# A change to a kernel

A Trainium2 kernel in raw Bass. Each change is traced through the code before it is run; then its result is given, and at the end why.

## The inputs

From the reference program:

~~~python
D_MODEL = 1024
BATCH = 1
SEQ = 256
DEPTH = 2
CHUNK = 64
CONV_CH = 512
CONV_WIDTH = 3
GLA_HEADS = 4
GLA_DK = 64
GLA_DV = 128
GLA_KW = GLA_HEADS * GLA_DK
GLA_VW = GLA_HEADS * GLA_DV
GATE_RANK = 16
GATE_NORMALIZER = 16.0
GATE_LOG_MIN = -1.0
MIX_WIDTH = CONV_CH + GLA_VW
IN_WIDTH = 3 * CONV_CH + 2 * GLA_KW + 2 * GLA_VW + GATE_RANK
IN_SPLITS = (
    CONV_CH,
    2 * CONV_CH,
    3 * CONV_CH,
    3 * CONV_CH + GLA_KW,
    3 * CONV_CH + 2 * GLA_KW,
    3 * CONV_CH + 2 * GLA_KW + GLA_VW,
    3 * CONV_CH + 2 * GLA_KW + 2 * GLA_VW,
)
D_FF = 2816
N_EXPERTS = 8
TOP_K = 2
D_FF_EXPERT = 2816
N_DENSE = (DEPTH + 1) // 2
N_MOE = DEPTH // 2
DEEPNORM_ALPHA = (2.0 * DEPTH) ** 0.25
DEEPNORM_BETA = (8.0 * DEPTH) ** -0.25
LN_EPS = 1e-5
RMS_EPS = 1e-6
N_A = DEPTH // 2
N_B = DEPTH - N_A
PLE_DIM = 256
FOX_HEADS = 16
FOX_HEAD_DIM = D_MODEL // FOX_HEADS
FOX_IN = 3 * D_MODEL + FOX_HEADS
FOX_GATE_BIAS = 3.0
MLA_HEADS = 16
QK_NOPE_DIM = 128
BLOCK_Q = 128
def setup_inputs(seed=0):
    out = dict(first_inputs(seed))
    for name, value in second_inputs(seed + 1).items():
        if name != "x":
            out[name + "_2"] = value
    return out
def setup_inputs(seed=0):
    import zlib
    import numpy as np
    out = dict(_drawn_inputs(seed))
    spreads = {}
    factors = {'gk_b': 8.0,
     'gla_norm_w': 5.828,
     'ple_b_gate_2': 8.0,
     'fox_b_f_2': 44.576,
     'mla_q_norm_2': 8.0,
     'kv_norm_2': 8.0}
    for name, (base, spread) in spreads.items():
        noise = np.random.default_rng([zlib.crc32(name.encode()), seed]).standard_normal(out[name].shape)
        drawn = base * np.exp(spread * noise) if base else spread * noise
        out[name] = __import__('jax').numpy.asarray(drawn.astype(out[name].dtype))
    for name, factor in factors.items():
        out[name] = (out[name] * factor).astype(out[name].dtype)
    return out
~~~

## The kernel

This version passes the check below. Parts that the changes do not touch are left out, as marked.

~~~python
from contextlib import ExitStack
from functools import partial
import numpy as np
import concourse.bass as bass
from concourse import mybir
F32 = mybir.dt.float32
F32R = mybir.dt.float32r
U32 = mybir.dt.uint32
ALU = mybir.AluOpType
ACT = mybir.ActivationFunctionType
AX = mybir.AxisListType
P = 128
S = 256
T = S // P
D = 1024
KD = D // P
# ... lines 17 to 21 left out
DV = 128
CHUNK = 64
KW = HEADS * DK
# ... lines 25 to 33 left out
FU = 256
# ... lines 35 to 41 left out
MLA_H = 16
NOPE = 128
ROPE = 64
VH = 128
QLORA = 384
KVLORA = 256
THETA = 10000.0
MASKED = -1e30
RW = 2
RD = 2
WSLOT = 4096
# ... lines 53 to 90 left out
HEAD_GROUPS = [(0, range(4 * m, 4 * m + 4)) for m in range(4)] + [(1, range(2 * m, 2 * m + 2)) for m in range(8)]
GROUPS = len(HEAD_GROUPS)
# ... lines 93 to 121 left out
    half = ROPE // 2
# ... lines 123 to 128 left out
class Tally:
    DELTA = {
# ... lines 131 to 133 left out
        "tr8": dict(tg=4),
        "gla": dict(g=12, w=6, dve=2, pool=2, lo=24, lin=18),
        "out1": dict(w=2, acc=2, lo=8, lin=4),
        "out2": dict(w=4, acc=2, lo=16, lin=12),
        "ln": dict(dve=2, pool=2, free=1, src=2, ln=1),
        "trs8": dict(tg=4, act=4),
        "trs16": dict(tg=8, act=8),
        "ffn": dict(g=2 * NU, tg=NU + 1, w=NU, d=NU, act=3 * NU + 1, lo=6 * NU),
        "moe": dict(lo=PAIR * PAIRS),
# ... lines 143 to 149 stand in the diff
        self.g = self.tg = self.w = self.d = self.act = self.dve = 0
        self.pool = self.acc = self.free = self.src = self.ln = self.lo = self.lin = 0
    def after(self, kind):
        new = Tally()
        e = self.DELTA[kind]
        new.g, new.tg = self.g + e.get("g", 0), self.tg + e.get("tg", 0)
        new.w, new.d = self.w + e.get("w", 0), self.d + e.get("d", 0)
        new.act, new.dve = self.act + e.get("act", 0), self.dve + e.get("dve", 0)
        new.pool, new.acc = self.pool + e.get("pool", 0), self.acc + e.get("acc", 0)
        new.free, new.src = self.free + e.get("free", 0), self.src + e.get("src", 0)
# ... lines 160 to 162 left out
def stages():
    plan = [("start", 0), ("ada", 0)]
# ... lines 165 to 179 left out
def build(nc, I, out):
    plan = stages()
# ... lines 182 to 200 left out
    with ExitStack() as ctx:
        def sb(name, cols, dt=F32, rows=P):
            return ctx.enter_context(nc.sbuf_tensor(name, [rows, cols], dt))
        def sem(name):
            return ctx.enter_context(nc.semaphore(name))
        G = ctx.enter_context(nc.psum_tensor("G", [P, 2, 512], F32))
        TB = ctx.enter_context(nc.psum_tensor("TB", [P, 2, 512], F32))
        A = ctx.enter_context(nc.psum_tensor("A", [P, 4, 512], F32))
        wide = [sb(f"wide{i}", WSLOT) for i in range(RW)]
# ... lines 210 to 214 left out
        sg = sb("silu_gate", T * FU)
        hbuf = sb("hidden", 2 * T * FU)
# ... lines 217 to 229 left out
        BIG = 2 * 4096
# ... lines 231 to 235 left out
        uh = split_tensor("u_hi", KD * S, arena_at)
# ... lines 237 to 255 left out
        yh = split_tensor("y_hi", 2 * KD * S, arena_at)
        yl = split_tensor("y_lo", 2 * KD * S, arena_at + 4 * BIG)
        def C(name):
            a, b = CONST_COLS[name]
            return con[:, a:b]
        ident, ones = C("ident"), C("ones")
        def area(at, *shape):
            size = 1
            for s in shape:
                size *= s
            v = arena[:, at:at + size]
            if len(shape) == 2:
                v = v.rearrange("p (a b) -> p a b", a=shape[0])
            if len(shape) == 3:
                v = v.rearrange("p (a b c) -> p a b c", a=shape[0], b=shape[1])
            return v
        uT = area(0, 16, S)
        src = area(4096, T, D)
# ... lines 274 to 293 left out
        cqT = area(2048, 3, S)
        ckvT = area(BIG + 15360, 2, S)
        krT = area(BIG + 15872, S)
        moe_sum = area(BIG, T, D)
        qnT = area(BIG, MLA_H, S)
        knT = area(BIG + 4096, MLA_H, S)
        vtok = area(BIG + 8192, T, 2 * D)
        qrT = area(BIG + 12288, MLA_H // 2, S)
        cq = area(BIG, T, QLORA)
        ckv = area(BIG, T, KVLORA)
# ... lines 304 to 310 stand in the diff
        krz = area(3072, 2, S)
        ncT = area(BIG + 14336, S)
        fls = area(BIG + 14624, T, FOX_H)
        flt = area(BIG + 14656, T, FOX_H)
        qnw = area(BIG + 14688, QLORA)
        kvnw = area(BIG + 15072, KVLORA)
        bfrow = area(BIG + 15328, FOX_H)
        gt = area(BIG, T, D)
        bgate = area(BIG + 2048, D)
# ... lines 320 to 328 left out
        rstd = small[:, 36:44].rearrange("p (t h) -> p t h", t=T)
        ssq = small[:, 44:52].rearrange("p (t h) -> p t h", t=T)
# ... lines 331 to 334 left out
        nmax = small[:, 76:78]
# ... lines 336 to 350 left out
        g_done = sem("g_done")
        g_read = sem("g_read")
# ... lines 353 to 355 left out
        acc_free = sem("acc_free")
        down_used = sem("down_used")
        act_ready = sem("act_ready")
        dve_ready = sem("dve_ready")
# ... lines 360 to 363 left out
        wide_full = [sem(f"wide_full{i}") for i in range(RW)]
        wide_full2 = [sem(f"wide_full2_{i}") for i in range(RW)]
        down_full = [sem(f"down_full{i}") for i in range(RD)]
        s_con = sem("con_loaded")
        s_x = sem("x_loaded")
        s_c = sem("c_loaded")
        s_rout = sem("router_loaded")
        s_ada = [sem(f"ada_bias{row}_loaded") for row in range(6)]
# ... lines 372 to 377 stand in the diff
        gla_low_lo = sem("gla_low_lo_ready")
        gla_low = sem("gla_low_product")
        gla_low_T = sem("gla_low_read")
        gla_logit = sem("gla_logits")
        gla_log = sem("gla_log_terms_ready")
# ... lines 383 to 433 left out
        max_ready = sem("max_ready")
# ... lines 435 to 486 left out
        def flat(ap):
            return {2: lambda a: a, 3: lambda a: a.rearrange("p a b -> p (a b)")}[len(ap.shape)](ap)
# ... lines 489 to 496 left out
        def _(sp):
# ... lines 498 to 506 left out
            def fill(view_k, kt, cols, freed_by):
                w = state_w["w"]
                dst = wide[w % RW][:, 0:kt * cols].rearrange("p (k c) -> p k c", k=kt)
                cut = (kt + 1) // 2
                wait_slot(0)
                sp.dma_start(dst[:, 0:cut], view_k[:, 0:cut]).then_inc(wide_full[w % RW], 16)
                wait_slot()
                sp.dma_start(dst[:, cut:kt], view_k[:, cut:kt]).then_inc(wide_full2[w % RW], 16)
                released.append(freed_by)
                state_w["w"] = w + 1
            def kview(w_ap):
                return w_ap.rearrange("(k p) c -> p k c", p=P)
# ... lines 519 to 560 left out
            for kind, arg, n, _ in steps:
# ... lines 562 to 607 left out
                elif kind == "moe":
                    gates, ups, dns = I["moe_w_gate"][0], I["moe_w_up"][0], I["moe_w_down"][0]
                    sp.wait_ge(ada_used, ADA_ROWS * DEPTH)
                    def load_piece(p, at):
                        what, e, u, q = PIECES[at]
                        dst, full, j, ring = raw_piece(n, at)
# ... lines 614 to 616 left out
                        if what == "down":
                            row = u * WCOLS + q * P
                            sp.dma_start(dst, dns[2 * p + e, row:row + P, :]).then_inc(full, 16)
# ... lines 620 to 624 left out
                        else:
                            part = (gates if what == "gate" else ups)[2 * p + e]
                            sp.dma_start(dst.rearrange("p (k f) -> p k f", k=2),
                                         kview(part)[:, 2 * q:2 * q + 2, u * WCOLS:(u + 1) * WCOLS]).then_inc(full, 16)
# ... lines 629 to 638 left out
                    for half in range(2):
                        released[half - RW] = (lo_ready, n.lo + (PAIRS - 1) * PAIR + UP_PIECES[84 + 4 * half - 1] + 1)
                elif kind == "kvdown":
                    fill(kview(I["kv_w_down_2"]), KD, KVLORA + ROPE, (g_done, n.g + 2))
                elif kind == "fox":
                    v = kview(I["fox_w_in_2"][0])
                    for c in range(6):
# ... lines 646 to 659 stand in the diff
                        fill(v[:, :, c * 512:(c + 1) * 512], KD, 512, (lo_ready, n.lo + 4 * c + 4))
                    fill(kview(I["ple_w_proj_2"][arg]), 2, D, (acc_done, n.acc + 2))
            for t in range(T):
                sp.wait_ge(src_ready, tallies[-1].src - T + t + 1)
                sp.dma_start(out[0, t * P:(t + 1) * P, :], x[:, t, :]).then_inc(s_out, 16)
            sp.wait_ge(s_out, 16 * T)
        @block.tensor
        def _(pe):
            def open_g(g):
                if not isinstance(g, int) or g >= 2:
                    pe.wait_ge(g_read, g - 1)
# ... lines 671 to 673 left out
            def wide_ready(w):
                pe.wait_ge(wide_full[w % RW], NEED_WIDE * (w // RW + 1))
                pe.wait_ge(wide_full2[w % RW], NEED_WIDE * (w // RW + 1))
            def slot(w, kt, cols):
                return wide[w % RW][:, 0:kt * cols].rearrange("p (k c) -> p k c", k=kt)
            def mm(o, lhsT, rhs, start, stop):
                return nc.tensor.matmul(o, lhsT, rhs, start=start, stop=stop, skip_group_check=True)
            def tok(t):
                return slice(t * P, (t + 1) * P)
            def project(g, t, aT, kt, rhs_of, cols):
                open_g(g)
                for k in range(kt):
                    last = mm(G[:, g % 2, 0:cols], aT[:, k, tok(t)], rhs_of(k), k == 0, k == kt - 1)
                return last.then_inc(g_done, 1)
            def project_T(g, lhs_of, aT, kt):
                open_g(g)
                for k in range(kt):
                    last = mm(G[:, g % 2, 0:S], lhs_of(k), aT[:, k, :], k == 0, k == kt - 1)
                return last.then_inc(g_done, 1)
# ... lines 693 to 697 left out
            def attention(n, g0, tg0, act0, scores_of, vcols):
                filled = [j for j, _, _ in bank_filled(vcols)]
                for i in range(GROUPS + 3):
                    if i < GROUPS:
                        t, heads = HEAD_GROUPS[i]
                        cols = P * (t + 1)
                        pe.wait_ge(g_read, g0 + max(0, i - 1))
                        for k, h in enumerate(heads):
                            last = scores_of(G[:, (g0 + i) % 2, k * cols:(k + 1) * cols], t, h)
                        last.then_inc(g_done, 1)
                    if 2 <= i < GROUPS + 2:
                        j = i - 2
                        pe.wait_ge(act_ready, act0 + j + 1)
                        transposes(tg0 + j, [probs[:, j % PROBS, tok(b)] for b in range(4)])
                    if i >= 3:
                        j = i - 3
                        t, heads = HEAD_GROUPS[j]
                        pe.wait_ge(t_evac, tg0 + j + 1)
                        if j == 0:
                            pe.wait_ge(acc_free, n.free)
                        if vcols == VH and t:
                            pe.wait_ge(acc_free, n.free + heads[0] // 4 + 1)
                        for k, h in enumerate(heads):
                            if vcols == VH:
                                o = A[:, h // 4, (h % 4) * VH:(h % 4 + 1) * VH]
                                v = vtok
                            else:
                                o = A[:, 2 * t + h // 8, (h % 8) * FOX_D:(h % 8 + 1) * FOX_D]
                                v = fv
                            for b in range(t + 1):
                                last = mm(o, pbT[:, j % 2, k * (t + 1) + b, :], v[:, b, h * vcols:(h + 1) * vcols],
                                          b == 0, b == t)
                        if j in filled:
                            last.then_inc(acc_done, 1)
# ... lines 732 to 1138 left out
            def ada_spread_rows(group, banks, js=range(4)):
                pe.wait_ge(ada_rows_ready, group + 1)
                for j in js:
                    if len(banks) == 1:
                        pe.wait_ge(ada_read, 4 * group + j)
                    elif group or j >= 2:
# ... lines 1145 to 1150 stand in the diff
                    pe.wait_ge(g_read, n.g) if n.g else None
                    if arg == 0:
                        pe.wait_ge(s_c, 16)
                        pe.wait_ge(one_ready, 1)
                        for k in range(KD):
                            last = mm(TB[:, 0, k:k + 1], c_row[:, tok(k)], one, True, True)
                        last.then_inc(c_turned, 1)
                        pe.wait_ge(cond_ready, 1)
                    for k in range(KD):
                        if k in GROUP_0_WIDE:
                            h = GROUP_0_WIDE.index(k)
                            w = n.w + h // 2
                            pe.wait_ge((wide_full, wide_full2)[h % 2][w % RW], NEED_WIDE * (w // RW + 1))
                            ada_product(wide[w % RW][:, h % 2 * ADA_COLS:(h % 2 + 1) * ADA_COLS], k, G[:, 0, :])
                        else:
                            ada_mini(arg, GROUP_0_DOWN.index(k), k, G[:, 0, :])
# ... lines 1167 to 1172 stand in the diff
                            transposes(n.tg + 2 * t + j, [x[:, t, tok(4 * j + k)] for k in range(4)])
                elif kind in ("trs8", "trs16"):
                    pe.wait_ge(t_evac, n.tg)
                    groups = 4 if kind == "trs16" else 2
                    view = x if arg == "x" else (src if kind == "trs8" else src2)
                    first = n.src - (2 if before == "mod" and index in tied else 1)
                    second_half = None
                    if before == "gla":
                        layer = plan[index - 1][1]
                        pe.wait_ge(g_read, n.g - 2)
# ... lines 1183 to 1185 left out
                        for t in range(T):
                            pe.wait_ge(g_read, n.g - 1 + t)
# ... lines 1188 to 1196 left out
                    for t in range(T):
                        pe.wait_ge(src_ready, n.src if t else first)
                        for j in range(groups):
                            transposes(n.tg + groups * t + j, [view[:, t, tok(4 * j + k)] for k in range(4)])
                elif kind == "gla":
# ... lines 1202 to 1223 left out
                    def running_sums(t):
# ... lines 1225 to 1228 left out
                        mm(bank[:, KW:2 * KW], C("suffix"), gk[:, t, :], True, True).then_inc(gla_cum, 1)
# ... lines 1230 to 1344 left out
                elif kind == "router":
# ... lines 1346 to 1352 left out
                    last.then_inc(g_done, 1)
                    pe.wait_ge(g_read, n.g + 1)
# ... lines 1355 to 1357 left out
                    last.then_inc(g_done, 1)
                    pe.wait_ge(dve_ready, n.dve + 2)
                    for t in range(T):
# ... lines 1361 to 1367 left out
                        last.then_inc(g_done, 1)
                elif kind == "kvdown":
                    pe.wait_ge(t_evac, n.tg)
                    wide_ready(n.w)
                    wv = slot(n.w, KD, KVLORA + ROPE)
                    for t in range(T):
                        project(n.g + t, t, uT, KD, lambda k: wv[:, k, :], KVLORA + ROPE)
                    pe.wait_ge(dve_ready, n.dve + 3)
                    transposes(n.tg, [ckv[:, t, tok(k)] for k in range(2) for t in range(T)])
                    transposes(n.tg + 1, [krd[:, t, :] for t in range(T)])
                elif kind == "fox":
# ... lines 1379 to 1383 left out
                    for t in range(T):
# ... lines 1385 to 1390 left out
                        last.then_inc(g_done, 1)
                    pe.wait_ge(dve_ready, n.dve + 2)
                    pe.wait_ge(g_read, n.g + 12)
                    for t in range(T):
                        o = TB[0:FOX_H, n.tg % 2, tok(t)]
                        last = mm(o, fls[:, t, :], C("tri"), True, t == 0)
                        if t:
                            last = mm(o, fls[:, 0, :], ones, False, True)
                    last.then_inc(t_done, 1)
                    pe.wait_ge(t_evac, n.tg + 1)
                    pe.wait_ge(g_read, n.g + 14)
                    def fox_scores(o, t, h):
                        mm(o, fqT[:, h // 2, tok(t)], fkz[:, h, 0:P * (t + 1)], True, False)
                        return mm(o, ident[:, h:h + 1].to_broadcast([P, P]), ncT[:, 0:P * (t + 1)], False, True)
# ... lines 1405 to 1448 stand in the diff
                    pe.wait_ge(g_read, n.g + 4)
                    transposes(n.tg, [ptok[:, t, tok(k)] for k in range(2) for t in range(T)])
                    pe.wait_ge(t_evac, n.tg + 1)
                    pe.wait_ge(acc_free, n.free)
                    wide_ready(n.w + 2)
                    wv = slot(n.w + 2, 2, D)
# ... lines 1455 to 1461 left out
        def _(act):
            act.dma_start(c_row, I["c"]).then_inc(s_c, 16)
            act.dma_start(x, I["x"][0].rearrange("(t p) c -> p t c", p=P)).then_inc(s_x, 16)
            step = [0]
            def link(ins):
                step[0] += 1
                ins.then_inc(act_step, 1)
                act.wait_ge(act_step, step[0])
            def evac(tg, dst, cols=4 * P, rows=P, func=ACT.Copy, scale=1.0):
                act.wait_ge(t_done, tg + 1)
                nc.scalar.activation(flat(dst), TB[0:rows, tg % 2, 0:cols], func, scale=scale).then_inc(t_evac, 1)
            def log_gate(g, dst, cols):
                act.wait_ge(g_done, g + 1)
                link(nc.scalar.activation(dst, G[:, g % 2, 0:cols], ACT.Abs))
                link(nc.scalar.activation(dst, dst, ACT.Exp, scale=-1.0))
                nc.scalar.activation(dst, dst, ACT.Ln, bias=1.0).then_inc(act_ready, 1)
            def sum_squares(g, t, h, cols, junk, signal):
                ins = nc.scalar.activation(junk, G[:, g % 2, h * cols:(h + 1) * cols], ACT.Square,
                                           accum_out=ssq[:, t, h:h + 1])
                if signal:
                    ins.then_inc(act_ready, 1)
            def attention(tg0, max0):
                for i in range(GROUPS + 2):
                    if i >= 2:
                        evac(tg0 + i - 2, pbT[:, i % 2])
                    if i < GROUPS:
                        t, heads = HEAD_GROUPS[i]
                        cols = P * (t + 1)
                        act.wait_ge(max_ready, max0 + i + 1)
                        for k, h in enumerate(heads):
                            part = probs[:, i % PROBS, k * cols:(k + 1) * cols]
                            last = nc.scalar.activation(part, part, ACT.Exp, bias=amax[:, i % PROBS, k:k + 1],
                                                        accum_out=rsum[:, t, h:h + 1])
                        last.then_inc(act_ready, 1)
            def linear(n, pieces, done=None, done_of=None, ring=(l_hi[0][:, :], l_hi[1][:, :]), slots=range(6)):
                for p in pieces:
                    c, q = divmod(p, 4)
                    w = n.w + slots[c]
                    if q % 2 == 0:
                        half = wide_full2 if q else wide_full
                        act.wait_ge(half[w % RW], NEED_WIDE * (w // RW + 1))
# ... lines 1503 to 1642 left out
            def dense_rounder(n):
                return rounder(n, 0, lambda j, c: act.wait_ge(g_done, c * 2 + n.g), True)
            def run_dense(n):
                piece = dense_rounder(n)
                def silu(c, t):
                    act.wait_ge(g_done, c * 2 + (n.g + t + 1))
                    nc.scalar.activation(sgt[:, t, :], G[:, t, 0:FU], ACT.Silu).then_inc(act_ready, 1)
                def turned(j, c):
                    act.wait_ge(t_done, c + (n.tg + 1))
                    nc.scalar.activation(hth[:, :], TB[:, (n.tg + j) % 2, :], ACT.Copy).then_inc(act_ready, 1)
                def turned_tile(t):
# ... lines 1654 to 1656 left out
                    nc.scalar.activation(hth[:, :].rearrange("p (f s) -> p f s", f=2)[at],
                                         TB[:, tg % 2, :].rearrange("p (f s) -> p f s", f=2)[at], ACT.Copy) \
                        .then_inc(act_ready, 1)
                def step(j, c):
# ... lines 1661 to 1677 left out
                        turned_tile(1)
                        return
                    piece(j + 1, c + 1, 0)
                    piece(j + 1, c + 1, 1)
                    silu(c, 0)
# ... lines 1683 to 1688 stand in the diff
                    nc.scalar.activation(condT, TB[:, 0, 0:KD], ACT.Silu).then_inc(cond_ready, 1)
                elif kind == "ada":
                    gather_rows(3 * arg, G[:, 0, :])
                    act.wait_ge(s_low, 16 * (arg + 1))
                    nc.scalar.activation(low_hi[:, :], low_raw, ACT.Copy).then_inc(gla_low_hi, 1)
                elif kind in ("trs8", "trs16"):
                    next_kind, m = split_early(index)
# ... lines 1696 to 1701 left out
                    dst = (yh if kind == "trs16" else uh)[:, :].rearrange("p (k s) -> p k s", k=4 * groups)
                    for i in range(T * groups):
                        t, j = turn_order(i, groups, before)
                        act.wait_ge(t_done, n.tg + i + 1)
                        nc.scalar.activation(dst[:, 4 * j:4 * j + 4, t * P:(t + 1) * P],
                                             TB[:, (n.tg + i) % 2, :].rearrange("p (k s) -> p k s", k=4), ACT.Copy) \
                            .then_inc(act_ready, 1)
                elif kind in ("out1", "out2"):
                    chunks = 2 if kind == "out1" else 4
                    for p in range(2, 4 * chunks):
                        c, q = divmod(p, 4)
                        w = n.w + c
                        if q % 2 == 0:
                            act.wait_ge((wide_full2 if q else wide_full)[w % RW], NEED_WIDE * (w // RW + 1))
                        if c < chunks - 1:
                            act.wait_ge(lin_used, n.lin + p - 1)
                        elif q >= 2:
                            act.wait_ge(lin_used, n.lin + p - 3)
# ... lines 1720 to 1725 stand in the diff
                        nc.scalar.activation(uT[:, 4 * j:4 * j + 4, t * P:(t + 1) * P],
                                             TB[:, (n.tg + i) % 2, :].rearrange("p (k s) -> p k s", k=4), ACT.Copy) \
                            .then_inc(t_evac, 1)
                elif kind == "gla":
                    def log_terms():
# ... lines 1731 to 1740 left out
                    def squares(t):
                        act.wait_ge(gla_out, T * arg + t + 1)
                        for h in range(HEADS):
                            last = nc.scalar.activation(hT[:, t * VW + h * DV:t * VW + (h + 1) * DV], A[:, 1 - t, h * DV:(h + 1) * DV], ACT.Square,
                                                        accum_out=ssq[:, t, h:h + 1])
                        last.then_inc(gla_squares, 1)
                    act.wait_ge(gla_low, arg + 1)
                    nc.scalar.activation(glowT[0:RANK, :], A[0:RANK, 0, 0:S], ACT.Copy).then_inc(gla_low_T, 1)
                    for p in range(2, 24):
# ... lines 1750 to 1758 left out
                        if p == 9:
                            for bank, dst in enumerate((gqT, gkT)):
                                act.wait_ge(gla_turned, 2 * arg + bank + 1)
                                nc.scalar.activation(flat(dst), A[:, bank, :], ACT.Copy).then_inc(gla_turns, 1)
# ... lines 1763 to 1768 left out
                        if p == 21:
                            for t in range(T):
                                act.wait_ge(g_done, n.g + 8 + t + 1)
                                nc.scalar.activation(proj[:, t, C_G:C_G + VW], gla_bank(4, t), ACT.Silu).then_inc(gla_silu, 1)
                    gather_rows(3 * arg + 2, A[:, 3, :])
                    act.wait_ge(g_done, n.g + 12)
                    if arg == 0:
                        act.wait_ge(s_rout, 16)
                        nc.scalar.activation(rout_hi[:, :], routw[:, :], ACT.Copy).then_inc(rout_hi_ready, 1)
                elif kind == "ffn":
                    run_dense(n)
                elif kind == "moe":
                    act.wait_ge(dve_ready, n.dve)
# ... lines 1782 to 1787 left out
                elif kind == "router":
                    act.wait_ge(src_ready, n.src)
                    for t in range(T):
                        nc.scalar.activation(l_hi[t][:, :], src[:, t, :], ACT.Copy).then_inc(moe_src_hi, 1)
                    act.wait_ge(dve_ready, n.dve + 1)
                    nc.scalar.activation(e2, gap, ACT.Exp).then_inc(act_ready, 1)
                elif kind == "kvdown":
                    for t in range(T):
                        act.wait_ge(g_done, n.g + t + 1)
                        sum_squares(n.g + t, t, 0, KVLORA, sg[:, t * KVLORA:(t + 1) * KVLORA], True)
                    evac(n.tg, ckvT)
                    evac(n.tg + 1, krT, S)
                elif kind == "fox":
                    linear(n, range(2, 24), g_done, lambda c: n.g + 2 * c + 2)
                    for t in range(T):
                        log_gate(n.g + 12 + t, flt[:, t, :], FOX_H)
                    evac(n.tg, ncT[0:FOX_H, :], S, FOX_H, ACT.Copy, -1.0)
# ... lines 1805 to 1814 stand in the diff
                elif kind == "ple":
                    linear(n, range(2, 8), g_done, lambda c: n.g + 2 * c + 2)
                    evac(n.tg, pT)
                    for t in range(T):
                        act.wait_ge(g_read, n.g + 3 + t)
                        nc.scalar.activation(gt[:, t, :], gt[:, t, :], ACT.Sigmoid).then_inc(act_ready, 1)
        @block.gpsimd
        def _(pool):
# ... lines 1823 to 1835 left out
            def load_gla(l):
                pool.dma_start(convw, bc(I["conv_w"][l])).then_inc(s_gla, 16)
                pool.dma_start(gnw, bc(I["gla_norm_w"][l])).then_inc(s_gla, 16)
                pool.dma_start(gkw2[0:RANK, :], I["gk_w2"][l]).then_inc(s_gla, 16)
                pool.dma_start(gkb[0:1, :], I["gk_b"][l:l + 1]).then_inc(s_gla, 16)
            def load_ada(l, rows):
                for row in rows:
                    pool.dma_start(mod[:, row, :], bc(I["ada_b"][l, row * D:(row + 1) * D])).then_inc(s_ada[row], 16)
            def load_ple(i):
                pool.dma_start(bgate, bc(I["ple_b_gate_2"][i])).then_inc(s_ple, 16)
                pool.dma_start(ptok, I["p_2"][i, 0].rearrange("(t p) c -> p t c", p=P)).then_inc(s_ple, 16)
            def root(dve, width):
                a = CONST_COLS["minushalf"][0]
                for t in range(T):
                    pool.wait_ge(dve_ready, dve + t + 1)
                    nc.gpsimd.tensor_tensor(rstd[:, t, 0:width], ve[:, t, 0:width], con[:, a:a + width],
                                            ALU.pow).then_inc(pool_ready, 1)
            def load_low(l):
                pool.dma_start(low_raw.rearrange("p (k r) -> p k r", k=KD),
                               I["w_in"][l].rearrange("(k p) c -> p k c", p=P)[:, :, C_LOW:C_LOW + RANK]).then_inc(s_low, 16)
# ... lines 1856 to 1861 left out
            pool.dma_start(routw[:, :].rearrange("p (k e) -> p k e", k=KD),
                           I["router_w"][0].rearrange("(k p) e -> p k e", p=P)).then_inc(s_rout, 16)
# ... lines 1864 to 1886 left out
        def _(dve):
            V = nc.vector
            step = [0]
            def link(ins):
                step[0] += 1
                ins.then_inc(dve_step, 1)
                dve.wait_ge(dve_step, step[0])
            def copy_out(g, dst, cols, scale=None):
                dve.wait_ge(g_done, g + 1)
                if scale is None:
                    V.tensor_copy(flat(dst), G[:, g % 2, 0:cols]).then_inc(g_read, 1)
                else:
                    V.tensor_scalar(dst, G[:, g % 2, 0:cols], scale, None, ALU.mult).then_inc(g_read, 1)
# ... lines 1900 to 1908 left out
            def rope(dst, lo, hi, cos, sin, t1):
                half = ROPE // 2
                link(V.tensor_tensor(t1, hi, sin, ALU.mult))
                link(V.tensor_tensor(dst[0], lo, cos, ALU.mult))
                link(V.tensor_tensor(dst[0], dst[0], t1, ALU.subtract))
                link(V.tensor_tensor(t1, lo, sin, ALU.mult))
                link(V.tensor_tensor(dst[1], hi, cos, ALU.mult))
                return V.tensor_tensor(dst[1], dst[1], t1, ALU.add)
            def attention(n, g0, tg0, max0, fox):
                banks = bank_filled(FOX_D if fox else VH)
                mask = con[:, CONST_COLS["open"][0]:CONST_COLS["causal"][1]]
                for i in range(GROUPS + 4):
                    if i < GROUPS:
                        t, heads = HEAD_GROUPS[i]
                        cols = P * (t + 1)
                        dve.wait_ge(g_done, g0 + i + 1)
                        if i >= PROBS:
                            dve.wait_ge(t_done, tg0 + i - PROBS + 1)
                        part = probs[:, i % PROBS].rearrange("p (h s) -> p h s", h=len(heads))
                        bank = G[:, (g0 + i) % 2].rearrange("p (h s) -> p h s", h=len(heads))
                        shut = (mask if t else C("causal")).unsqueeze(1).to_broadcast([P, len(heads), cols])
                        if fox:
                            V.tensor_tensor(part, bank, shut, ALU.add).then_inc(g_read, 1)
                        else:
                            V.scalar_tensor_tensor(out=part, in0=bank, scalar=float((NOPE + ROPE) ** -0.5), in1=shut,
                                                   op0=ALU.mult, op1=ALU.add).then_inc(g_read, 1)
                        dve.wait_ge(g_read, g0 + i + 1)
                        V.tensor_reduce(amax[:, i % PROBS, 0:len(heads)], part, AX.X, ALU.max, negate=True) \
                            .then_inc(max_ready, 1)
                    for at, (j, t, b) in enumerate(banks):
                        if j == i - 4:
                            weighted(n, at, t, b, fox)
                dve.wait_ge(acc_free, n.free + len(banks))
            def weighted(n, at, t, b, fox):
                width, size = (FOX_D, 8) if fox else (VH, 4)
                heads = slice(b * size, (b + 1) * size)
# ... lines 1945 to 1955 left out
            def add_rows(l, group, banks, js=range(4)):
                for j in js:
                    row, half = 2 * group + j // 2, j % 2
                    dst = mod[:, row, half * 512:(half + 1) * 512]
# ... lines 1960 to 1987 left out
            def run_packed(n):
# ... lines 1989 to 2002 left out
                def add(p, e, t, bank):
                    first = p == 0 and e == 0
                    dve.wait_ge(moe_scattered, 2 * (2 * p + e) + t + 1)
                    acc = A[:, bank:bank + 2, :].rearrange("p h c -> p (h c)")
# ... lines 2007 to 2070 left out
            def run_all(n, i):
# ... lines 2072 to 2088 left out
                def behind(at):
# ... lines 2090 to 2100 left out
                    if ends and u == UNITS - 1:
                        for t in range(T):
                            acc = A[:, 2 * t:2 * t + 2, :].rearrange("p h c -> p (h c)")
# ... lines 2104 to 2174 left out
            def residual(arg, n, before, t):
                how, which = arg
                acc = A[:, 2 * t:2 * t + 2, :].rearrange("p h c -> p (h c)")
                if before == "moe":
                    acc = moe_sum[:, t, :]
# ... lines 2180 to 2201 left out
                V.tensor_scalar(ve[:, t, 0:1], mv[:, t, 1:2], (4.0 if arg[0] == "half" else 1.0) * LN_EPS, None,
                                ALU.add).then_inc(dve_ready, 1)
# ... lines 2204 to 2252 left out
            for index, (kind, arg, n, before) in enumerate(steps):
# ... lines 2254 to 2267 left out
                elif kind == "gla":
# ... lines 2269 to 2287 left out
                    def states(c):
                        dve.wait_ge(gla_kv, 3 * arg + c + 1)
                        dve.wait_ge(gla_dec_ready, arg + 1)
                        for f in range(2):
                            r = slice(DK * f, DK * f + DK)
                            for a in range(2):
                                kv = A[r, c % 2, a * KW + f * DV:a * KW + (f + 1) * DV]
# ... lines 2295 to 2371 left out
                    def read_out(c, b):
                        at = GLA_CHUNKS[c]
                        dst = proj[:, b, at * 512:(at + 1) * 512]
# ... lines 2375 to 2438 left out
                elif kind == "router":
# ... lines 2440 to 2467 left out
                    dve.wait_ge(dve_ready, n.dve + 2)
# ... lines 2469 to 2474 left out
                    for t in range(T):
                        g = n.g + 2 + t
                        dve.wait_ge(g_done, g + 1)
# ... lines 2478 to 2481 left out
                        V.tensor_copy(nmax[0:1, 0:1], G[0:1, g % 2, 0:1]).then_inc(g_read, 1)
                    V.tensor_scalar(crowded[:, :], gap[:, 0:1], float(P), None, ALU.is_gt).then_inc(dve_ready, 1)
                elif kind == "kvdown":
# ... lines 2485 to 2488 left out
                    for t in range(T):
                        g = n.g + t
                        cos = C("cos").rearrange("p (t c) -> p t c", t=T)[:, t, :]
                        sin = C("sin").rearrange("p (t c) -> p t c", t=T)[:, t, :]
# ... lines 2493 to 2496 left out
                        V.scalar_tensor_tensor(out=ckv[:, t, :], in0=G[:, g % 2, 0:KVLORA], scalar=rstd[:, t, 0:1], in1=kvnw,
                                               op0=ALU.mult, op1=ALU.mult).then_inc(g_read, 1)
                    V.tensor_copy(nmax[0:1, 0:1], rstd[0:1, 0, 0:1]).then_inc(dve_ready, 1)
                elif kind == "fox":
# ... lines 2501 to 2515 left out
                    for t in range(T):
                        log_sigmoid(n.g + 12 + t, flt[:, t, :], FOX_H, n.act + 1 + t)
                        V.tensor_copy(fls[:, t, :], flt[:, t, :]).then_inc(dve_ready, 1)
                    dve.wait_ge(g_read, n.g + 14)
                    attention(n, n.g + 14, n.tg + 1, 0, True)
                    V.tensor_copy(nmax[0:1, 0:1], rinv[0:1, 0, 0:1]).then_inc(src_ready, T)
                elif kind == "mla":
# ... lines 2523 to 2557 stand in the diff
                    linear(n, 2, lambda c, b: V.tensor_tensor(gt[:, b, c * 512:(c + 1) * 512], linear_bank(c, b),
                                                              bgate[:, c * 512:(c + 1) * 512], ALU.add))
NAMES = ["x", "c", "ada_w", "ada_b", "w_in", "conv_w", "gk_w2", "gk_b", "gla_norm_w", "w_out", "ln1_g", "ln1_b",
         "ln2_g", "ln2_b", "ffn_w_gate", "ffn_w_up", "ffn_w_down", "router_w", "moe_w_gate", "moe_w_up",
         "moe_w_down", "p_2", "ffn1_w_in_2", "ffn1_w_out_2", "ffn2_w_in_2", "ffn2_w_out_2", "ln_g_2", "ln_b_2",
         "ple_w_gate_2", "ple_b_gate_2", "ple_w_proj_2", "fox_w_in_2", "fox_b_f_2", "fox_w_o_2", "mla_w_dq_2",
         "mla_q_norm_2", "mla_w_uq_2", "mla_w_o_2", "kv_w_down_2", "kv_norm_2", "kv_w_up_2"]
# ... lines 2565 to 2579 left out
~~~

## The check

Each version is built for the chip and then run in the instruction-level simulator with its race detector on. The run must end, and the outputs must be finite and agree with the reference within bounds. A version can fail by a data race, a semaphore race, a deadlock, NaN or inf, wrong values, a read of memory that it has not written, or a refusal by the build. The simulator fills memory that was never written with NaN and refuses most reads of bytes that still belong to an earlier tile. The race detector takes semaphore waits and drains, with what follows from them, as order. Queue order serves between TensorE's matmuls and transposes, except in the row-tile case below; on another engine it does not order a compute instruction's write after an earlier compute instruction's read, whatever the distance. It also counts as data races, when nothing orders them, two engines on one PSUM bank and 32-partition quadrant, reads included; two matmuls from different row tiles of one tiling mode into one bank and quadrant; and two Pool instructions in which different Q7 cores both read or both write the same 16 partitions, the cores being counted from each operand's start partition. A wait on an engine's compute instruction covers its earlier compute instructions. Most reads of SBUF or PSUM bytes last written under another tensor's name are refused, padding included.

## Change 1, to the kernel above

~~~diff
--- before.py
+++ after.py
@@ -143,7 +143,7 @@
         "router": dict(g=4, act=1, dve=3),
         "kvdown": dict(g=2, tg=2, w=1, act=2, dve=3, pool=2),
         "fox": dict(g=14 + GROUPS, tg=1 + GROUPS, w=7, act=2 + GROUPS, dve=2, acc=4, free=4, src=2, lo=24, lin=18),
-        "mla": dict(g=2 + 24 + 24 + GROUPS, tg=2 + 4 + GROUPS, w=7, act=2 + GROUPS, dve=3, pool=2, acc=8, free=8, src=2),
+        "mla": dict(g=24 + 24 + GROUPS, tg=2 + 4 + GROUPS, w=7, act=2 + GROUPS, dve=3, pool=2, acc=8, free=8, src=2),
         "ple": dict(g=4, tg=1, w=3, act=2, acc=2, lo=8, lin=6),
     }
     def __init__(self):
@@ -304,7 +304,7 @@
         krd = area(BIG + 512, T, 2 * ROPE)
         qr_raw = area(4096, T, MLA_H, ROPE)
         qr_rot = area(6144, T, MLA_H, ROPE)
-        ropetmp = area(BIG + 4096, MLA_H, ROPE // 2)
+        ropetmp = sg[:, 0:2 * ROPE].rearrange("p (h d) -> p h d", h=4)
         fqT = area(BIG, KD, S)
         fv = area(BIG + 4096, T, D)
         fkz = area(BIG + 6144, FOX_H, S)
@@ -372,6 +372,8 @@
         mini_full = [sem(f"ada_rows_loaded{i}") for i in range(RD)]
         c_turned = sem("c_turned")
         one_ready = sem("one_ready")
+        dq_done = sem("mla_queries_down")
+        dq_read = sem("mla_queries_down_read")
         s_gla = sem("gla_params_loaded")
         s_low = sem("gla_low_weights_loaded")
         gla_low_hi = sem("gla_low_hi_ready")
@@ -646,14 +648,14 @@
                         fill(v[:, :, c * 512:(c + 1) * 512], KD, 512, (lo_ready, n.lo + 4 * c + 4))
                     fill(v[:, :, 3 * D:3 * D + FOX_H], KD, FOX_H, (g_done, n.g + 14))
                 elif kind == "mla":
-                    fill(kview(I["mla_w_dq_2"][0]), KD, QLORA, (g_done, n.g + 2))
+                    kv = I["kv_w_up_2"].rearrange("(k p) h d -> p k (h d)", p=P)
+                    fill(kv[:, :, 0:2048], 2, 2048, (g_done, n.g + 12))
+                    fill(kview(I["mla_w_dq_2"][0]), KD, QLORA, (dq_done, 2))
+                    fill(kv[:, :, 2048:4096], 2, 2048, (g_done, n.g + 24))
                     v = I["mla_w_uq_2"][0].rearrange("(k p) h d -> p k (h d)", p=P)
                     cols = 4 * (NOPE + ROPE)
                     for c in range(4):
-                        fill(v[:, :, c * cols:(c + 1) * cols], 3, cols, (g_done, n.g + 2 + 6 * c + 6))
-                    v = I["kv_w_up_2"].rearrange("(k p) h d -> p k (h d)", p=P)
-                    for c in range(2):
-                        fill(v[:, :, c * 2048:(c + 1) * 2048], 2, 2048, (g_done, n.g + 26 + 12 * c + 12))
+                        fill(v[:, :, c * cols:(c + 1) * cols], 3, cols, (g_done, n.g + 24 + 6 * c + 6))
                 elif kind == "ple":
                     v = kview(I["ple_w_gate_2"][arg])
                     for c in range(2):
@@ -1145,6 +1147,16 @@
                         pe.wait_ge(ada_read, 4 * group + j - 1)
                     mm(banks[j % len(banks)], ones[32 * j:32 * j + 1, :], ada_rows[32 * j:32 * j + 1, :], True, True) \
                         .then_inc(ada_spread, 1)
+            def kv_up(n, c):
+                w = n.w + 2 * c
+                wide_ready(w)
+                wr = wide[w % RW][:, :].rearrange("p (k h d) -> p k h d", k=2, h=8)
+                g = n.g + 12 * c
+                for h in range(8):
+                    project_T(g + h, lambda k: wr[:, k, h, 0:NOPE], ckvT, 2)
+                for q in range(2):
+                    for t in range(T):
+                        project(g + 8 + 2 * q + t, t, ckvT, 2, lambda k: wr[:, k, 4 * q:4 * q + 4, NOPE:NOPE + VH], 4 * VH)
             second_half = None
             for index, (kind, arg, n, before) in enumerate(steps):
                 if kind == "ada":
@@ -1167,6 +1179,8 @@
                     pe.wait_ge(s_con, 16)
                     ada_spread_rows(3 * arg, (G[:, 1, :], G[:, 0, :]))
                 elif kind == "tr8":
+                    if plan[index + 1][0] == "mla":
+                        kv_up(n, 0)
                     for t in range(T):
                         pe.wait_ge(src_ready, n.src - T + t + 1)
                         for j in range(2):
@@ -1405,44 +1419,37 @@
                     attention(n, n.g + 14, n.tg + 1, n.act + 2, fox_scores, FOX_D)
                 elif kind == "mla":
                     pe.wait_ge(t_evac, n.tg)
-                    wide_ready(n.w)
-                    wv = slot(n.w, KD, QLORA)
-                    for t in range(T):
-                        project(n.g + t, t, uT, KD, lambda k: wv[:, k, :], QLORA)
-                    pe.wait_ge(g_read, n.g + 2)
+                    wide_ready(n.w + 1)
+                    wv = slot(n.w + 1, KD, QLORA)
+                    pe.wait_ge(acc_free, n.free)
+                    for t in range(T):
+                        for k in range(KD):
+                            last = mm(A[:, t, 0:QLORA], uT[:, k, tok(t)], wv[:, k, :], k == 0, k == KD - 1)
+                        last.then_inc(dq_done, 1)
+                    kv_up(n, 1)
+                    pe.wait_ge(dq_read, 2)
                     transposes(n.tg, [cq[:, t, tok(k)] for k in range(2) for t in range(T)])
                     transposes(n.tg + 1, [cq[:, t, tok(2)] for t in range(T)])
                     pe.wait_ge(t_evac, n.tg + 2)
                     for c in range(4):
-                        wide_ready(n.w + 1 + c)
-                        wv = slot(n.w + 1 + c, 3, 4 * (NOPE + ROPE))
-                        wr = wide[(n.w + 1 + c) % RW][:, 0:12 * (NOPE + ROPE)].rearrange(
+                        wide_ready(n.w + 3 + c)
+                        wr = wide[(n.w + 3 + c) % RW][:, 0:12 * (NOPE + ROPE)].rearrange(
                             "p (k h d) -> p k h d", k=3, h=4)
-                        g = n.g + 2 + 6 * c
+                        g = n.g + 24 + 6 * c
+                        for t in range(T):
+                            project(g + t, t, cqT, 3, lambda k: wr[:, k, :, NOPE:NOPE + ROPE], 4 * ROPE)
                         for h in range(4):
-                            project_T(g + h, lambda k: wr[:, k, h, 0:NOPE], cqT, 3)
-                        for t in range(T):
-                            project(g + 4 + t, t, cqT, 3, lambda k: wr[:, k, :, NOPE:NOPE + ROPE], 4 * ROPE)
+                            project_T(g + 2 + h, lambda k: wr[:, k, h, 0:NOPE], cqT, 3)
                     pe.wait_ge(dve_ready, n.dve + 3)
                     for j in range(4):
                         transposes(n.tg + 2 + j, [qr_rot[:, t, 4 * j + 2 * a:4 * j + 2 * a + 2, :].rearrange(
                             "p h d -> p (h d)") for a in range(2) for t in range(T)])
-                    for c in range(2):
-                        wide_ready(n.w + 5 + c)
-                        wr2 = wide[(n.w + 5 + c) % RW][:, :].rearrange("p (k h d) -> p k h d", k=2, h=8)
-                        g = n.g + 26 + 12 * c
-                        for h in range(8):
-                            project_T(g + h, lambda k: wr2[:, k, h, 0:NOPE], ckvT, 2)
-                        for q in range(2):
-                            for t in range(T):
-                                project(g + 8 + 2 * q + t, t, ckvT, 2,
-                                        lambda k: wr2[:, k, 4 * q:4 * q + 4, NOPE:NOPE + VH], 4 * VH)
                     pe.wait_ge(t_evac, n.tg + 6)
-                    pe.wait_ge(g_read, n.g + 50)
+                    pe.wait_ge(g_read, n.g + 48)
                     def mla_scores(o, t, h):
                         mm(o, qnT[:, h, tok(t)], knT[:, h, 0:P * (t + 1)], True, False)
                         return mm(o, qrT[:, h // 2, tok(t)], krz[:, h % 2, 0:P * (t + 1)], False, True)
-                    attention(n, n.g + 50, n.tg + 6, n.act + 2, mla_scores, VH)
+                    attention(n, n.g + 48, n.tg + 6, n.act + 2, mla_scores, VH)
                 elif kind == "ple":
                     linear(n, 2, uhv, ulv, 2, open_banks(n), linear_bank, g_done, True, second_half=second_half)
                     pe.wait_ge(s_ple, 32 * (arg + 1))
@@ -1683,6 +1690,17 @@
                     silu(c, 1)
                     turned(j, c)
                 roll(act, NU, step)
+            def read_bank(g, dst, cols):
+                act.wait_ge(g_done, g + 1)
+                nc.scalar.activation(flat(dst), G[:, g % 2, 0:cols], ACT.Copy).then_inc(g_read, 1)
+            def kv_read(n, c):
+                g = n.g + 12 * c
+                act.wait_ge(g_read, g)
+                for h in range(8):
+                    read_bank(g + h, knT[:, 8 * c + h, :], S)
+                for q in range(2):
+                    for t in range(T):
+                        read_bank(g + 8 + 2 * q + t, vtok[:, t, (2 * c + q) * 512:(2 * c + q + 1) * 512], 512)
             for index, (kind, arg, n, before) in enumerate(steps):
                 if kind == "start":
                     act.wait_ge(c_turned, 1)
@@ -1720,6 +1738,8 @@
                         nc.scalar.activation(out_tiles(c == chunks - 1, q)[0][:, :],
                                              wide[w % RW][:, q * 1024:(q + 1) * 1024], ACT.Copy).then_inc(hi_ready, 1)
                 elif kind == "tr8":
+                    if plan[index + 1][0] == "mla":
+                        kv_read(n, 0)
                     for i in range(2 * T):
                         t, j = divmod(i, 2)
                         act.wait_ge(t_done, n.tg + i + 1)
@@ -1805,10 +1825,17 @@
                     attention(n.tg + 1, 0)
                 elif kind == "mla":
                     for t in range(T):
-                        act.wait_ge(g_done, n.g + t + 1)
-                        sum_squares(n.g + t, t, 0, QLORA, hbuf[:, t * QLORA:(t + 1) * QLORA], True)
+                        act.wait_ge(dq_done, t + 1)
+                        nc.scalar.activation(hbuf[:, t * QLORA:(t + 1) * QLORA], A[:, t, 0:QLORA], ACT.Square,
+                                             accum_out=ssq[:, t, 0:1]).then_inc(act_ready, 1)
+                    kv_read(n, 1)
                     evac(n.tg, cqT[:, 0:2, :])
                     evac(n.tg + 1, cqT[:, 2, :], S)
+                    for c in range(4):
+                        g = n.g + 24 + 6 * c + 2
+                        act.wait_ge(g_read, g)
+                        for h in range(4):
+                            read_bank(g + h, qnT[:, 4 * c + h, :], S)
                     for j in range(4):
                         evac(n.tg + 2 + j, qrT[:, 2 * j:2 * j + 2, :])
                     attention(n.tg + 6, GROUPS)
@@ -2523,35 +2550,27 @@
                     for t in range(T):
                         mean_eps(t, 1, QLORA, n.act + 1 + t)
                     for t in range(T):
-                        g = n.g + t
                         dve.wait_ge(pool_ready, n.pool + t + 1)
-                        V.scalar_tensor_tensor(out=cq[:, t, :], in0=G[:, g % 2, 0:QLORA], scalar=rstd[:, t, 0:1], in1=qnw,
-                                               op0=ALU.mult, op1=ALU.mult).then_inc(g_read, 1)
-                    for c in range(4):
-                        g = n.g + 2 + 6 * c
-                        for h in range(4):
-                            copy_out(g + h, qnT[:, 4 * c + h, :], S)
-                        for t in range(T):
-                            copy_out(g + 4 + t, qr_raw[:, t, 4 * c:4 * c + 4, :], 4 * ROPE)
-                    dve.wait_ge(g_read, n.g + 26)
-                    half = ROPE // 2
-                    for t in range(T):
-                        cos = C("cos").rearrange("p (t c) -> p t c", t=T)[:, t:t + 1, :].to_broadcast([P, MLA_H, half])
-                        sin = C("sin").rearrange("p (t c) -> p t c", t=T)[:, t:t + 1, :].to_broadcast([P, MLA_H, half])
-                        link(rope((qr_rot[:, t, :, 0:half], qr_rot[:, t, :, half:ROPE]), qr_raw[:, t, :, 0:half],
-                                  qr_raw[:, t, :, half:ROPE], cos, sin, ropetmp))
-                    V.tensor_copy(nmax[0:1, 0:1], rstd[0:1, 0, 0:1]).then_inc(dve_ready, 1)
+                        V.scalar_tensor_tensor(out=cq[:, t, :], in0=A[:, t, 0:QLORA], scalar=rstd[:, t, 0:1], in1=qnw,
+                                               op0=ALU.mult, op1=ALU.mult).then_inc(dq_read, 1)
                     for odd in range(2):
                         V.tensor_scalar(krz[:, odd, :], krT, C("chunks")[:, odd:odd + 1], None, ALU.mult)
-                    for c in range(2):
-                        g = n.g + 26 + 12 * c
-                        for h in range(8):
-                            copy_out(g + h, knT[:, 8 * c + h, :], S)
-                        for q in range(2):
-                            for t in range(T):
-                                copy_out(g + 8 + 2 * q + t, vtok[:, t, (2 * c + q) * 512:(2 * c + q + 1) * 512], 512)
-                    dve.wait_ge(g_read, n.g + 50)
-                    attention(n, n.g + 50, n.tg + 6, GROUPS, False)
+                    half = ROPE // 2
+                    for c in range(4):
+                        heads = slice(4 * c, 4 * c + 4)
+                        g = n.g + 24 + 6 * c
+                        dve.wait_ge(g_read, g)
+                        for t in range(T):
+                            copy_out(g + t, qr_raw[:, t, heads, :], 4 * ROPE)
+                        for t in range(T):
+                            dve.wait_ge(g_read, g + t + 1)
+                            cos = C("cos").rearrange("p (t c) -> p t c", t=T)[:, t:t + 1, :].to_broadcast([P, 4, half])
+                            sin = C("sin").rearrange("p (t c) -> p t c", t=T)[:, t:t + 1, :].to_broadcast([P, 4, half])
+                            link(rope((qr_rot[:, t, heads, 0:half], qr_rot[:, t, heads, half:ROPE]),
+                                      qr_raw[:, t, heads, 0:half], qr_raw[:, t, heads, half:ROPE], cos, sin, ropetmp))
+                    V.tensor_copy(nmax[0:1, 0:1], rstd[0:1, 0, 0:1]).then_inc(dve_ready, 1)
+                    dve.wait_ge(g_read, n.g + 48)
+                    attention(n, n.g + 48, n.tg + 6, GROUPS, False)
                     V.tensor_copy(nmax[0:1, 0:1], rinv[0:1, 0, 0:1]).then_inc(src_ready, T)
                 elif kind == "ple":
                     dve.wait_ge(s_ple, 32 * (arg + 1))
~~~

### Trace

1. The hunks, in order.
   - `Tally`: mla's `g` goes from 50+GROUPS to 48+GROUPS.
   - `ropetmp`: moves from the arena at BIG+4096 to `sg[:, 0:128]`, four heads of 32.
   - Semaphores: `dq_done` and `dq_read` are new.
   - SP: the mla fills become kv0, dq, kv1, uq0..3.
   - PE: `kv_up` is new, and `tr8` before mla runs `kv_up(n, 0)`. In mla the dq product goes to A banks 0 and 1, then `kv_up(n, 1)`. Each uq chunk projects the rope part first.
   - ACT: `read_bank` and `kv_read` are new. ACT now reads G for `knT`, `vtok` and `qnT`, and squares come from A.
   - DVE: `cq` is read from A, `krz` moves earlier, rope runs per chunk, and attention starts at n.g+48.

2. Counts. G now carries 24 kv products, 24 uq products and 12 attention groups, so 60. GROUPS is 4+8=12 and the old total was 62, so bank parity for later stages such as `G[:, t, 0:FU]` is kept. `act` is two squares plus 12. `dve` is two `mean_eps` plus one. `tg` is 2+4+12. `dq_done` and `dq_read` each get two increments, and mla appears with weight index 0 only. `tr8` changes only `tg`, so n.g and n.w in `tr8` equal those in the following mla.

3. Wide slots. Let W=n.w. kv0 is W, dq W+1, kv1 W+2, uq W+3..W+6: seven, as `w=7` says. kv1 reuses kv0's slot after `(g_done, n.g + 12)`, which is the last product of `kv_up(n, 0)`. uq0 reuses dq's slot after `(dq_done, 2)`. uq1 reuses kv1's after n.g+24. uq2 waits for n.g+30, the end of uq0; the last, uq3, for n.g+36. PE uses n.w+2*c for c=0,1, then n.w+1 and n.w+3+c. Sizes are 4096, 3072 and 2304 columns against WSLOT 4096. Consistent.

4. Could `g_read` be met by different engines' increments? ACT enters `kv_read(n,0)` with `act.wait_ge(g_read, g)` at g=n.g, so DVE's earlier increments are complete. It adds 12, then waits for n.g+12 and adds 12 more. DVE waits for n.g+24 before `copy_out(g + t, ...)`, making n.g+26. ACT waits for `g = n.g + 24 + 6 * c + 2`, makes n.g+30, and DVE waits for n.g+30. The last chunk has DVE from 42 to 44 and ACT from 44 to 48. DVE then waits for n.g+48 before attention increments. At every hand-over the second engine waits on the full previous total, so the increments form one chain.

5. G banks. `open_g(g)` waits for g-1, so product g-2 of the same bank has been read. At n.g+24 PE needs n.g+23, which is an ACT read; at n.g+26 it needs n.g+25, a DVE read ordered after ACT's. Readers alternate on separate banks and are themselves ordered. No bank is read while PE writes it.

6. Is there a cycle? In `tr8` PE does 12 kv products before the transposes, and ACT does 12 reads before its evacuations. DVE's layer norm reaches `src_ready` through Pool's root, and nothing printed there needs the new reads. In mla PE issues dq, kv1, then waits for `dq_read`. ACT squares on `dq_done`, then reads kv1, then evacuates. DVE gets `act_ready`, Pool gives `rstd`, and DVE increments `dq_read`. Then PE projects rope, DVE copies, ACT reads four heads. PE does not wait for `dve_ready` until all four chunks are issued. SP's loads depend only on earlier PE and DVE work. No cycle.

7. A banks. Could dq overwrite the previous layer's sum while DVE reads it? `pe.wait_ge(acc_free, n.free)` comes first, the same total attention demands before bank 0. Bank t: ACT squares wait for `dq_done`; DVE reads after Pool's result, which follows `act_ready`. So ACT and DVE on bank t are ordered, and bank 1's square against bank 0's read is different banks. Attention writes A after `pe.wait_ge(dq_read, 2)`, which covers both readers. 384 columns fit a bank.

8. Early writes to the arena. `knT` is BIG+4096..8192 and `vtok` BIG+8192..12288. `ckvT` at BIG+15360, `krT` at BIG+15872, and `qnw` at BIG+14688 lie outside. `moe_sum` and `cq` end by BIG+2048. ACT's first write follows `g_done` n.g+1, which covers every earlier PE read. The old `ropetmp` would have overlapped `knT`, and it has moved. Whether some DVE or Pool scratch of the layer norm lies in this range is in left-out lines.

9. Is `ckvT` complete when `kv_up(n, 0)` reads it? ACT writes it in kvdown with `t_evac`. PE has no new wait in `tr8`, so the order rests on an earlier wait. A `trs8` stage carries `pe.wait_ge(t_evac, n.tg)`; the plan's lines are left out, though a feed-forward between kvdown and the mla `tr8` would supply it.

10. `qnT` begins on `cq`'s bytes. ACT writes head 0 after `g_done` n.g+27, later on PE than the transposes that read `cq`. PE's matmuls complete in order, so those reads are over.

11. `sg` as scratch. Its earlier DVE reads fed the hidden product and PE's accumulation, on whose `down0_used` and `down_used` the residual depends. Within rope every step is linked, the last included, so each reuse of `ropetmp` follows a completed read. `qr_raw` is read after `dve.wait_ge(g_read, g + t + 1)`. The broadcasts are [P,4,32] on all operands.

12. `krz` has no increment of its own. It precedes DVE's `copy_out`s, and PE waits for `dve_ready` n.dve+3 and g_read n.g+48, both later on DVE. `krz` at 3072..3584 misses `uT` (0..2048) and `cqT` (2048..2816). Its earlier users on PE precede `dq_done`.

13. Attention inputs. `knT`, `vtok` and `qnT` are ACT writes, and g_read n.g+48 is ACT's last increment. `qrT` is covered by t_evac n.tg+6. ACT may read PSUM and write SBUF, so the operands are legal.

14. No fault follows from printed lines. The riskiest access is ACT's early write of `knT` in `tr8` together with PE's early read of `ckvT`. The former is closed toward PE by `act.wait_ge(g_done, g + 1)`, the latter by an intervening `pe.wait_ge(t_evac, n.tg)`. What remains open is the left-out layout and plan, with a data race as the likeliest failure. The forecast is a pass.

Verdict before the run: it passes the check (chance of passing: 80 in 100).

### Result

The version passed the check. It also gave the right result on a Trainium2 chip.

## Why change 1 passed

A near version failed with a data race:

~~~text
RaceCondition: Single-core race (core 0)
READ(probs_72) without proper synchronization with prior op WRITE(probs_72) which is DVE instruction #1751, but this READ is only synchronized with DVE instructions through #1750.
Prior Instruction I-23999 : DVE TensorScalarPtr wait:S[g_done]>=199 out=[dt.float32@probs_72_set:[[2048, 128], [1, 512]]] in=[dt.float32@G_set:[[1024, 128], [1, 512]], 0.07216878364870322, dt.float32@con_set+1280:[[1682, 128], [0, 4], [1, 128]]] op0=AluOpType.mult reverse0=False op1=AluOpType.add reverse1=False apply_transpose=False is_tensor_scalar_addr=False is_scalar_tensor_tensor=True is_tensor_tensor_scan=False negate_second_output=False  update:S[g_read]++1
[cut]
~~~

From that version to this one:

~~~diff
--- before.py
+++ after.py
@@ -2572,5 +2572,4 @@
                     dve.wait_ge(g_read, n.g + 48)
                     attention(n, n.g + 48, n.tg + 6, GROUPS, False)
-                    attention(n, n.g + 50, n.tg + 6, GROUPS, False)
                     V.tensor_copy(nmax[0:1, 0:1], rinv[0:1, 0, 0:1]).then_inc(src_ready, T)
                 elif kind == "ple":
~~~

The near version calls DVE's `attention` twice, first with base `n.g + 48` and then with `n.g + 50`. Inside, DVE writes `probs` with an increment of `g_read`, and the following `tensor_reduce` reads it behind `dve.wait_ge(g_read, g0 + i + 1)`. That wait orders the pair only if its value equals the total including this write.

With `g=24 + 24 + GROUPS` and base `n.g + 48`, the total before group i is `n.g + 48 + i`, so the wait needs the new increment. The first call's 12 groups bring the total to `n.g + 60`. The second call's first wait is `n.g + 51`, already met, so its reduce is not held for the write.

The message fits. The READ of `probs_72` is synchronized only through DVE #1750, while the write is #1751, with the mla scale 0.0721... and a mask of 4 heads by 128, the shape of a t=0 group. Likely it is group 0 of the second call. The message does not name the reader. The deciding rule, that queue position on DVE does not make a read see the previous write, comes from the message; the Vector engine page, "The DRAIN you can't avoid", says the same of the chip. This version has one call.

The trace in hindsight. The forecast was right. Step 4's count of `g_read` up to n.g+48 decided it, but it stopped before `dve.wait_ge(g_read, g0 + i + 1)`, the wait the near version breaks.
Step 5, "Readers alternate on separate banks": false. DVE's two and ACT's four reads per chunk each cover both banks; the `g_read` waits order them.
Step 12, "`uT` (0..2048)": `area(0, 16, S)` spans 0..4096, with `krz` inside; only its first 8 blocks are used here. "both later on DVE": n.g+48 is ACT's last increment; `dve_ready` n.dve+3 covers `krz`.
Step 9, "PE has no new wait in `tr8`": `kv_up` brings `wide_ready` and `open_g` waits there; what it lacks is a new wait on `t_evac`.
Step 11 omits ACT's kvdown squares into `sg`.
Steps 8, 9 and 12 rested partly on left-out lines, step 2 on an unseen plan. The pass settles the layout and `ckvT` doubts for the check.

To carry over. When a change renumbers the base of a shared counting semaphore, check that each same-engine wait between a write and its read equals the total including that write, and that no call with the old base is left.
